# A change to a kernel

A Trainium2 kernel in raw Bass. Each change is traced through the code before it is run; then its result is given, and at the end why.

## The inputs

From the reference program:

~~~python
D_MODEL = 1024
BATCH = 1
SEQ = 256
DEPTH = 1
CHUNK = 64
Q_BLOCK = 128
D_A = D_MODEL // 2
N_A = 64
H_A = D_A // N_A
LORA_W = max(32, int(round(1.8 * D_A ** 0.5 / 32)) * 32)
LORA_A = max(32, int(round(1.8 * D_A ** 0.5 / 32)) * 32)
LORA_G = max(32, int(round(0.6 * D_A ** 0.8 / 32)) * 32)
LNX_EPS = 64e-5
D_B = D_MODEL // 2
HD_B = 64
H_B = D_B // HD_B
D_FF = ((8 * D_MODEL // 3 + 255) // 256) * 256
RMS_EPS = 1e-6
SHIFT_COLS = 3 * D_A + LORA_W + LORA_A + LORA_G
FOX_COLS = 3 * D_B + H_B
IN_COLS = SHIFT_COLS + FOX_COLS + 2 * D_MODEL
GRID_W = 64
CTX_LEN = 256
RET_HEADS = 4
RET_DK = 256
RET_DV = 512
RET_CHUNK = 128
FOURIER_GROUPS = 4
FOURIER_DG = 256
D_FF_2 = 2816
ROPE_BASE = 10000.0
EPS = 1e-6
N_MOD = 9
RET_QK = RET_HEADS * RET_DK
RET_V = RET_HEADS * RET_DV
FOURIER_W = FOURIER_GROUPS * FOURIER_DG
IN_COLS_2 = 2 * RET_QK + 2 * RET_V + FOURIER_W + 2 * D_MODEL
_drawn_inputs = setup_inputs
def setup_inputs(seed=0):
    out = dict(first_inputs(seed))
    for name, value in second_inputs(seed + 1).items():
        if name != "x":
            out[name + "_2"] = value
    return out
def setup_inputs(seed=0):
    import zlib
    import numpy as np
    out = dict(_drawn_inputs(seed))
    spreads = {}
    factors = {'rwkv_w_up': 8.0,
     'rwkv_a0': 5.093,
     'rwkv_k_k': 4.852,
     'rwkv_k_a': 3.773,
     'rwkv_lnx_g': 4.125,
     'rwkv_lnx_b': 8.0,
     'fox_q_norm': 7.586,
     'fox_k_norm': 8.0,
     'ffn2_norm': 2.987,
     'c_ctx_2': 3.62,
     'b_ada_2': 3.15,
     'norm_ffn1_2': 8.0,
     'norm_mix_2': 8.0,
     'ret_gn_w_2': 25.451,
     'norm_ffn2_2': 30.2,
     'norm_final_2': 8.094}
    for name, (base, spread) in spreads.items():
        noise = np.random.default_rng([zlib.crc32(name.encode()), seed]).standard_normal(out[name].shape)
        drawn = base * np.exp(spread * noise) if base else spread * noise
        out[name] = __import__('jax').numpy.asarray(drawn.astype(out[name].dtype))
    for name, factor in factors.items():
        out[name] = (out[name] * factor).astype(out[name].dtype)
    return out
~~~

## The kernel

This version passes the check below. Parts that the changes do not touch are left out, as marked.

~~~python
from contextlib import ExitStack
import numpy as np
import concourse.bass as bass
from concourse import mybir
F32 = mybir.dt.float32
F32R = mybir.dt.float32r
ALU = mybir.AluOpType
ACT = mybir.ActivationFunctionType
AX_X = mybir.AxisListType.X
P = 128
ROWS = 256
DM = 1024
KT = DM // P
# ... lines 14 to 20 left out
RH, RDV = 4, 512
UNIT = 2048
RING = 3
# ... lines 24 to 26 left out
PHASE = {}
def _phase(name, marks):
    PHASE[name] = len(MARKS)
# ... lines 30 to 51 left out
MARK0 = [0]
# ... lines 53 to 67 left out
NORM_H = {n: k for k, n in enumerate(("na", "nb", "nf", "nc", "ne", "ng", "nh", "ni"))}
# ... lines 69 to 77 left out
NPAR = _n
# ... lines 79 to 85 left out
def build(nc, stream, xin, params, consts, lora, bada, rope, dft, iota, out):
    with ExitStack() as ctx:
        sems = {}
        def S(name):
            if name not in sems:
                sems[name] = ctx.enter_context(nc.semaphore(name))
            return sems[name]
        def sb(name, shape, off, dt=F32):
            return nc.alloc_sbuf_tensor_at(name, shape, dt, offset=off)
# ... lines 95 to 102 left out
        A0 = CON0 + 9216
        B1, B2, C0 = HHI0 + 8192, HLO0 + 8192, XC0 + 8192
        RAW = [sb(f"RAW{i}", [P, UNIT], RAW0 + i * UNIT * 4) for i in range(RING)]
        W_HI = [sb(f"W_HI{i}", [P, UNIT], HI0 + i * UNIT * 4, F32R) for i in range(RING)]
        W_LO = [sb(f"W_LO{i}", [P, UNIT], LO0 + i * UNIT * 4, F32R) for i in range(RING)]
        H_HI = sb("H_HI", [P, 2, KT, ROWS], HHI0, F32R)
        H_LO = sb("H_LO", [P, 2, KT, ROWS], HLO0, F32R)
        XC = sb("XC", [P, 2, KT, ROWS], XC0)
        HID_HI = sb("HID_HI", [P, 2, 512], D0, F32R)
        HID_LO = sb("HID_LO", [P, 2, 512], D0 + 4096, F32R)
        SILU = sb("SILU", [P, 2, 512], D0 + 8192)
# ... lines 114 to 119 stand in the diff
        MOD = sb("MOD", [P, 72, 2], off)
        off += 576
# ... lines 122 to 127 stand in the diff
        off += 128
        LG = sb("LG", [P, 5, 8], off)
        off += 160
# ... lines 131 to 136 left out
        def par(name, i=0, n=1, rows=P):
            a = PCOLS[name][0]
            return PAR[0:rows, a + i:a + i + n]
# ... lines 140 to 193 left out
        RK = sb("RK", [P, 2, KT, ROWS], A0)
        RV = sb("RV", [P, 4, RH * RDV], A0 + 16384)
        RQ = sb("RQ", [P, KT, ROWS], A0 + 49152)
        ROPE = sb("ROPE", [P, 2, ROWS], A0 + 57344)
        RT = sb("RT", [P, 4, ROWS], A0 + 59392)
# ... lines 199 to 223 left out
        BK8 = [PS[:, i] for i in range(8)]
# ... lines 225 to 229 left out
        psum_ready = S("psum_ready")
        landed = [S(f"landed{i}") for i in range(RING)]
# ... lines 232 to 235 left out
        def split_hi(act, s, j=None, j0=0):
            if s >= NW:
                return
            u = raw(s)
            if j is None:
                act.wait_ge(landed[u % RING], 16 * (u // RING + 1))
                if s >= RING:
                    act.wait_ge(psum_ready, MARK0[s - RING + 1])
            else:
                act.wait_ge(landed[u % RING], (j - j0) * 16 + 16 * (u // RING + 1))
                act.wait_ge(psum_ready, (j - j0) * 12 + MARK0[s - RING + 1])
            nc.scalar.activation(W_HI[s % RING][:], RAW[u % RING][:], ACT.Copy).then_inc(hi_done, 1)
        def split_lo(dve, s, j=None, j0=0):
            if s >= NW:
                return
            u = raw(s)
            dve.wait_ge(hi_done, s + 1 if j is None else (j - j0) * 3 + s + 1)
            nc.vector.tensor_tensor(W_LO[s % RING][:], RAW[u % RING][:], W_HI[s % RING][:].bitcast(F32),
                                    ALU.subtract).then_inc(lo_done, 1)
        def three(acc, w_hi, w_lo, x_hi, x_lo, first, last):
            nc.tensor.matmul(acc, w_hi, x_hi, start=first, stop=False)
            nc.tensor.matmul(acc, w_hi, x_lo, start=False, stop=False)
            return nc.tensor.matmul(acc, w_lo, x_hi, start=False, stop=last)
# ... lines 259 to 265 stand in the diff
                kind, n = ORDER[u - RING]
                if kind == "w":
                    sp.wait_ge(lo_done, n + 1 if j is None else (j - j0) * 3 + n + 1)
                else:
                    sp.wait_ge(ada_used, n + 1)
            def load(u, j=None, j0=0):
# ... lines 272 to 274 left out
                sp.dma_start(RAW[u % RING][:], src).then_inc(landed[u % RING], 16)
            u = 0
            while u < NU:
# ... lines 278 to 284 left out
                    u += n // 3 * 3
                else:
                    load(u)
# ... lines 288 to 295 stand in the diff
            pool.dma_start(XC[:, 1], xin[1]).then_inc(S("ctx_in"), 16)
            pool.wait_ge(S("x_out1"), 8)
            pool.dma_start(ROPE[:], rope).then_inc(S("rope_in"), 16)
            pool.wait_ge(psum_ready, MARK0[PHASE["ret_g"]])
            pool.dma_start(IOTA[:], iota).then_inc(S("iota_in"), 16)
            pool.wait_ge(S("pv_done"), RH)
# ... lines 302 to 307 left out
        def _(pe):
            def wait_unit(s, j=None, j0=0):
                pe.wait_ge(lo_done, s + 1 if j is None else (j - j0) * 3 + s + 1)
# ... lines 311 to 315 left out
            def norm(name, tmp=NT):
                for k in range(KT):
                    norm_sum(name, k, tmp)
            def ffn(f, name, halves, h_name, then):
                n = halves * ROWS
                s0 = PHASE[name]
                rh = (lambda k: H_HI[:, 0:halves, k])
                rl = (lambda k: H_LO[:, 0:halves, k])
                def up(t, s, j=None, j0=0):
                    wait_unit(s, j, j0)
                    tt = f * FT + t
# ... lines 327 to 340 stand in the diff
                    pe.wait_ge(S("hid_lo"), a if j is None else (j - j0) * 2 + a)
                    sl = s % RING
                    for m in range(KT):
                        d = f * 88 + i * 8 + m
                        if d >= 4:
                            pe.wait_ge(S("down_added"), d - 3 if j is None else (j - j0) * 8 + d - 3)
                        for t in range(2):
                            c = (t * KT + m) * P
                            last = three(BK8[4 + m % 4][:, 0:n], W_HI[sl][:, c:c + P], W_LO[sl][:, c:c + P],
                                         HID_HI[:, t, 0:n], HID_LO[:, t, 0:n], t == 0, t == 1)
                        last.then_inc(psum_ready, 1)
                        if i == 10 and m >= 3:
                            norm_sum(then, m - 3)
                    if i == 10:
                        for k in range(5, KT):
                            norm_sum(then, k)
                up(0, s0)
                up(1, s0 + 1)
                with pe.Fori(1, 11) as j:
                    up(2, s0 + 2, j, 1)
                    down(0, s0 + 3, j, 1)
                    up(3, s0 + 4, j, 1)
                down(10, s0 + 32)
            def cols(name, banks, rhs_hi, rhs_lo, n, out_sem, kt=KT, tiles=2, first=None, behind=None):
                s0 = PHASE[name]
# ... lines 366 to 387 stand in the diff
                for q in range(n_chunks):
                    s = PHASE[name] + 2 * q
                    for half in range(2):
                        wait_unit(s + half)
                        for r, (h, r0) in enumerate(rts):
                            if half == 0 and (q * len(rts) + r) >= len(banks):
                                pe.wait_ge(S(out_sem), q * len(rts) + r - len(banks) + 1)
                            bank = BK8[banks[(q * len(rts) + r) % len(banks)]]
                            for k4 in range(4):
                                k = half * 4 + k4
                                sl = (s + half) % RING
                                c = k4 * 512
                                st, sp_ = (k == 0), (k == 7)
                                xh, xl = H_HI[:, h, k, r0:r0 + P], H_LO[:, h, k, r0:r0 + P]
# ... lines 402 to 405 left out
                            if half == 1 or r == len(rts) - 1:
                                last.then_inc(psum_ready, 1)
            ada_at = [0]
            def ada(n):
                for m in range(ada_at[0], min(ada_at[0] + n, ADA * 4)):
                    d, k, q = m // 4, m % 8, m // 8
                    u = RAW_OF[("a", d)]
                    if m == 0:
                        pe.wait_ge(S("sc_done"), 1)
                    if m % 4 == 0:
                        pe.wait_ge(landed[u % RING], 16 * (u // RING + 1))
                    z = MODR - 2 + MODR * k - 2 * q
                    last = nc.tensor.matmul(ADAP[0:MODR], SCZ[:, z:z + MODR], RAW[u % RING][:, (m % 4) * 512:(m % 4 + 1) * 512],
                                            start=(m == 0), stop=(m == ADA * 4 - 1))
                    if m % 4 == 3:
                        last.then_inc(ada_used, 1)
                ada_at[0] = min(ada_at[0] + n, ADA * 4)
            pe.wait_ge(S("con_in"), 16)
# ... lines 424 to 426 left out
            xh, xl = (lambda k: H_HI[:, 0, k]), (lambda k: H_LO[:, 0, k])
            cols("rwkv_in", [4, 5, 6, 0], xh, xl, ROWS, "pre_out", first=("norm_h", KT * NORM_H["nb"]))
            pe.wait_ge(S("pre_out"), 14)
            cols("fox_qk", [4, 5, 6, 0], xh, xl, ROWS, "fqk_out")
# ... lines 431 to 436 stand in the diff
                                        LOR[0:32, 0], start=True, stop=True)
            last.then_inc(S("lora_z"), 1)
            for i in range(IT):
# ... lines 440 to 466 left out
            pe.wait_ge(S("aa_done"), 1)
            spread(STA[:], 5, "bon")
            stat(TMP, 2, "fq")
# ... lines 470 to 476 stand in the diff
            pe.wait_ge(S("gg_done"), 1)
            for h in range(NH):
                if h >= 4 and h % 2 == 0:
# ... lines 480 to 631 left out
            cols("rwkv_proj", [0, 1, 2, 3], lambda k: YA_HI[:, k], lambda k: YA_LO[:, k], ROWS, "oa_out", kt=4, tiles=4)
            pe.wait_ge(S("yb_split"), 1)
            pe.wait_ge(S("oa_out"), 8)
# ... lines 635 to 648 stand in the diff
            rows("ret_v", 512, 4, [(0, 0), (0, P), (1, 0), (1, P)], [4, 5, 6, 7, 0, 1, 2, 3], "rv_out", 0)
            pe.wait_ge(S("rv_out"), 16)
            for h in range(RH + 1):
                if h < RH:
                    if h >= 1:
                        pe.wait_ge(S("pt_out"), h)
                    for kt in range(4):
                        half, k0 = kt // 2, (kt % 2) * P
# ... lines 657 to 679 left out
            pe.wait_ge(S("rn_done"), RH)
# ... lines 681 to 712 left out
            cols("out2", [4, 5, 0, 1], lambda k: M2_HI[:, k], lambda k: M2_LO[:, k], ROWS, "x_out2", first=("m2_split", 0),
                 behind={2: lambda: [norm_sum("ni", k) for k in range(3)], 3: lambda: [norm_sum("ni", k) for k in range(3, KT)]})
            ffn(3, "ffn4", 1, "ni", "nj")
# ... lines 716 to 721 stand in the diff
            def root(name):
                act.wait_ge(S("norm_ssq"), NORM[name] + 1)
                A(STD[:], NORM_BANK[name], ACT.Sqrt, scale=1.0 / DM, bias=par("epsr")).then_inc(S("norm_std"), 1)
            def round_rows(name, half, k, shift=None, tmp=NT):
                act.wait_ge(S("norm_t"), KT * NORM_H[name] + k + 1)
                if shift is None:
                    ins = A(H_HI[:, half, k], tmp[:, k], ACT.Copy)
                else:
                    ins = A(H_HI[:, half, k], tmp[:, k], ACT.Identity, bias=MOD[:, shift[0] + k, shift[1]:shift[1] + 1])
                ins.then_inc(S("norm_hi"), 1)
            def ffn(f, name, halves):
                n = halves * ROWS
                s0 = PHASE[name]
                def silu(t, mark, j=None, j0=0):
                    tt = f * FT + t
                    if tt >= 2:
                        act.wait_ge(S("hid_prod"), tt - 1 if j is None else (j - j0) * 2 + tt - 1)
                    act.wait_ge(psum_ready, mark if j is None else (j - j0) * 12 + mark)
                    A(SILU[:, t % 2, 0:n], BK8[2 * (t % 2)][:, 0:n], ACT.Silu).then_inc(S("silu"), 1)
                m0 = MARK0[s0]
                split_hi(act, s0 + 2)
                silu(0, m0 + 1)
                split_hi(act, s0 + 3)
                silu(1, m0 + 3)
                def body(j, j0, i):
                    s, m = s0 + 2 + 3 * (i - 1), m0 + 4 + 12 * (i - 1)
                    split_hi(act, s + 2, j, j0)
                    split_hi(act, s + 3, j, j0)
                    silu(2 * i, m + 1, j, j0)
                    split_hi(act, s + 4, j, j0)
                    silu(2 * i + 1, m + 11, j, j0)
                with act.Fori(1, 10) as j:
                    body(j, 1, 1)
# ... lines 755 to 771 stand in the diff
            for k in range(KT):
                round_rows("nb", 0, k)
            s0 = PHASE["rwkv_in"]
            m0 = MARK0[s0]
            for t in range(14):
                if t % 2 == 0:
                    split_hi(act, s0 + t // 2 + 2)
                act.wait_ge(psum_ready, m0 + t + 1)
# ... lines 780 to 782 left out
            for t in range(8):
                if t % 2 == 0:
                    split_hi(act, s0 + t // 2 + 2)
                act.wait_ge(psum_ready, m0 + t + 1)
# ... lines 787 to 791 left out
            for r in range(2):
                act.wait_ge(psum_ready, m0 + 2 + r)
# ... lines 794 to 808 left out
            A(STA[:], STA[:], ACT.Sqrt).then_inc(S("kk_rt"), 1)
            act.wait_ge(S("stat_sum"), STAT["fq"] + 1)
            act.wait_ge(S("stat_bc"), STAT["bon"] + 1)
            A(STA[:], BK8[2][0:NH, 0:ROWS], ACT.Sqrt, scale=1.0, bias=par("epsq", 0, 1, NH)).then_inc(S("fq_rt"), 1)
            act.wait_ge(S("stat_sum"), STAT["fk"] + 1)
            act.wait_ge(S("stat_bc"), STAT["fq"] + 1)
            A(STA[:], BK8[2][0:NH, 0:ROWS], ACT.Sqrt, scale=1.0 / 64, bias=par("epsr", 0, 1, NH)).then_inc(S("fk_rt"), 1)
            act.wait_ge(S("f_x"), 1)
            A(F3[:], F1[:], ACT.Abs).then_inc(S("f_act"), 1)
# ... lines 818 to 864 left out
            A(STA[:], BK8[2][0:NH, 0:ROWS], ACT.Sqrt, scale=1.0 / 64, bias=par("epsl", 0, 1, NH)).then_inc(S("var_rt"), 1)
            act.wait_ge(ada_used, ADA)
            A(MROW[:], ADAP[0:MODR], ACT.Copy).then_inc(S("mod_rows"), 1)
            for name, dst, banks, sem in (("rwkv_proj", OA, [0, 1, 2, 3], "oa_out"), ("fox_proj", OB, [4, 5, 6, 0], "ob_out")):
                s0 = PHASE[name]
                m0 = MARK0[s0]
                for t in range(8):
                    if t % 4 == 0:
# ... lines 873 to 878 stand in the diff
                for t in range(16):
                    if t in before:
                        before[t]()
                    if t % 2 == 0:
                        split_hi(act, s0 + t // 2 + 2)
                    if t >= 4:
# ... lines 885 to 908 stand in the diff
            for k in range(KT):
                square("ne", 0, k, "nd_x", k + 1)
            root("ne")
# ... lines 912 to 932 stand in the diff
            for h in range(RH):
                split_hi(act, s0 + h + 2)
# ... lines 935 to 940 stand in the diff
                split_hi(act, s0 + 2 * q + 3)
                for r in range(4):
                    act.wait_ge(psum_ready, MARK0[s0 + 2 * q + 1] + r + 1)
                    A(RV[:, r, 512 * q:512 * (q + 1)], BK8[[4, 5, 6, 7, 0, 1, 2, 3][(4 * q + r) % 8]], ACT.Copy).then_inc(S("rv_out"), 1)
            for h in range(RH + 1):
# ... lines 946 to 958 left out
                if h >= 1:
# ... lines 960 to 962 left out
                    A(RST[:, 0], BK8[7][:, 0:ROWS], ACT.Sqrt, scale=1.0 / RDV, bias=par("epsr")).then_inc(S("rvar_rt"), 1)
            s0 = PHASE["ret_g"]
            m0 = MARK0[s0]
            for t in range(16):
# ... lines 967 to 970 left out
                act.wait_ge(psum_ready, m0 + t + 1)
                A(SGG[:, t % 2], BK8[[4, 5, 6, 0][t % 4]][:, 0:ROWS], ACT.Silu).then_inc(S("rg_out"), 1)
            s0 = PHASE["four_in"]
            for q in range(2):
                split_hi(act, s0 + 2 * q + 2)
                split_hi(act, s0 + 2 * q + 3)
                for r in range(2):
                    act.wait_ge(psum_ready, MARK0[s0 + 2 * q + 1] + r + 1)
                    A(FX[:, r, 512 * q:512 * (q + 1)], BK8[2 * q + r], ACT.Copy).then_inc(S("fx_out"), 1)
            for q in range(8):
# ... lines 981 to 984 left out
                A(ZZ[:, (q // 2) % 2, q % 2, ROWS:512], BK8[4 + q % 2][:, ROWS:512], ACT.Copy, scale=-1.0).then_inc(S("zz_out"), 1)
            s0 = PHASE["ret_proj"]
            for t in range(8):
                split_hi(act, s0 + t + 2)
                act.wait_ge(psum_ready, MARK0[s0] + t + 1)
                A(OR[:, t], BK8[[2, 3, 6, 7][t % 4]][:, 0:ROWS], ACT.Copy).then_inc(S("or_out"), 1)
            s0 = PHASE["four_proj"]
            for t in range(8):
                if t % 2 == 0:
                    split_hi(act, s0 + t // 2 + 2)
                act.wait_ge(psum_ready, MARK0[s0] + t + 1)
                A(OF[:, t], BK8[[4, 5, 0, 1][t % 4]][:, 0:ROWS], ACT.Copy).then_inc(S("of_out"), 1)
# ... lines 997 to 1008 stand in the diff
        @block.vector
        def _(dve):
            V = nc.vector
            count = [0]
            def link(ins):
                count[0] += 1
                ins.then_inc(S("dve_link"), 1)
                dve.wait_ge(S("dve_link"), count[0])
            def scale(name, half, k, gain, dst, sem="norm_t"):
                V.scalar_tensor_tensor(out=dst[:, k], in0=XC[:, half, k], scalar=gain(k), in1=RSTD[:],
                                       op0=ALU.mult, op1=ALU.mult).then_inc(S(sem), 1)
            def rest(name, half, k, shift=None, tmp=NT):
                dve.wait_ge(S("norm_hi"), KT * NORM_H[name] + k + 1)
                hi = H_HI[:, half, k].bitcast(F32)
                if shift is None:
                    ins = V.tensor_tensor(H_LO[:, half, k], tmp[:, k], hi, ALU.subtract)
                else:
                    ins = V.scalar_tensor_tensor(out=H_LO[:, half, k], in0=tmp[:, k], scalar=MOD[:, shift[0] + k, shift[1]:shift[1] + 1],
                                                 in1=hi, op0=ALU.add, op1=ALU.subtract)
                ins.then_inc(S("norm_h"), 1)
            def reciprocal(name):
                dve.wait_ge(S("norm_std"), NORM[name] + 1)
                link(V.reciprocal(RSTD[:], STD[:]))
            def norm(name, half, gain, shift=None, tmp=NT):
                reciprocal(name)
                for k in range(KT + 2):
                    if k < KT:
                        scale(name, half, k, gain, tmp)
                    if k >= 2:
                        rest(name, half, k - 2, shift, tmp)
            def ffn(f, name, halves, gate):
# ... lines 1040 to 1042 left out
                def hidden(t, mark, dmark, j=None, j0=0):
# ... lines 1044 to 1046 left out
                    dve.wait_ge(psum_ready, x(mark, 12))
# ... lines 1048 to 1050 left out
                    if dmark is not None:
                        dve.wait_ge(psum_ready, x(dmark, 12))
# ... lines 1053 to 1056 left out
                def add(i, ms, mark, j=None, j0=0):
# ... lines 1058 to 1142 left out
            V.reciprocal(STA[:], STA[:]).then_inc(S("stat_st"), 1)
            dve.wait_ge(S("stat_bc"), STAT["kk"] + 1)
            link(V.tensor_tensor(KK[:], KK[:], pair(3), ALU.mult))
            dve.wait_ge(S("stat_sum"), STAT["bon"] + 1)
            V.tensor_copy(STA[:], BK8[2][0:NH, 0:ROWS]).then_inc(S("stat_st"), 1)
# ... lines 1148 to 1153 stand in the diff
                dve.wait_ge(S(f"{name}_rt"), 1)
                V.reciprocal(STA[:], STA[:]).then_inc(S("stat_st"), 1)
                dve.wait_ge(S("stat_bc"), STAT[name] + 1)
# ... lines 1157 to 1168 left out
            V.tensor_tensor(TMP[:], LS[:], SG[:], ALU.subtract).then_inc(S("ls_done"), 1)
            dve.wait_ge(S("f_act"), 3)
            link(V.tensor_tensor(F3[:], F3[:], F2[:], ALU.subtract))
            V.tensor_tensor_scan(STB[:], F4[:], F3[:], 0.0, ALU.mult, ALU.add).then_inc(S("lf_cum"), 1)
# ... lines 1173 to 1181 left out
            for h in range(NH + 1):
                if h < NH:
# ... lines 1184 to 1190 left out
                    V.tensor_tensor(SCO[:, h % 2, P:384], b[:, P:384], NCB[:, h], ALU.add).then_inc(S("sco_out"), 1)
# ... lines 1192 to 1224 left out
            for n in range(NC, 6 * NC):
                c = n % NC
                if n < 5 * NC:
                    dve.wait_ge(S("xz"), n - NC + 1)
                    V.tensor_tensor(XM[:, c], XM[:, c], heads(2 + n % 2), ALU.add).then_inc(S("x_out"), 1)
                dve.wait_ge(S("zx"), n - NC + 1)
                V.tensor_tensor(XT[:, c], XT[:, c], heads(4 + n % 2), ALU.add).then_inc(S("x_out"), 1)
# ... lines 1232 to 1239 left out
            for c in range(NC):
                dve.wait_ge(S("sa"), c + 1)
                for p in range(2):
                    V.tensor_tensor(AVR[0:CH, c].rearrange("p (i q v) -> p i q v", q=2, v=CH)[:, :, p],
                                    BK8[p][0:CH, 0:256].rearrange("p (i v) -> p i v", v=CH),
                                    UM[:, c].rearrange("p (i q) v -> p i q v", q=2)[:, :, p], ALU.add).then_inc(S("sa_out"), 1)
# ... lines 1246 to 1258 left out
            V.reciprocal(STA[:], STA[:]).then_inc(S("stat_st"), 1)
# ... lines 1260 to 1264 left out
            link(V.tensor_tensor(YY[:], YY[:], BO[:], ALU.add))
            link(V.tensor_tensor(YY[:], YY[:], GG[:], ALU.mult))
            link(V.tensor_copy(YA_HI[:], YY[:]))
# ... lines 1268 to 1276 stand in the diff
                                 ADAP[:, 0:4 * MODR].rearrange("p (j q n) -> p j q n", j=4, n=2), ALU.add))
            for g, (chunk, who, m) in enumerate(((1, 0, "m1"), (1, 1, "m1"), (4, 0, "m2"), (4, 1, "m2"), (7, 0, "m3"))):
                V.scalar_tensor_tensor(out=GAIN[:, g], in0=MOD[:, 8 * chunk:8 * chunk + 8, who], scalar=1.0, in1=par(m, 0, 8),
                                       op0=ALU.add, op1=ALU.mult)
            for g, (chunk, who, f) in enumerate(((2, 0, 0.5), (2, 1, 0.5), (5, 0, 1.0), (8, 0, 0.5))):
# ... lines 1282 to 1287 stand in the diff
                dve.wait_ge(S(ob_sem), 8)
                for m in range(KT):
                    split_lo(dve, s0 + m + 2)
# ... lines 1291 to 1301 left out
            def out_add(name, banks, gate, sem):
                s0 = PHASE[name]
                for m in range(KT):
                    if m % 2 == 0:
                        split_lo(dve, s0 + m // 2 + 2)
# ... lines 1307 to 1320 stand in the diff
            link(V.tensor_tensor(LG[:, 0], LG[:, 0], LG[:, 1], ALU.mult))
            link(V.tensor_tensor(LG[:, 1], LG[:, 0], LG[:, 0], ALU.mult))
            link(V.tensor_scalar(LG[:, 2], LG[:, 1], 1.0 / 17, None, ALU.mult))
# ... lines 1324 to 1326 left out
            link(V.tensor_scalar(LG[:, 1], par("dec", 0, 8), 0.0, None, ALU.min))
            link(V.scalar_tensor_tensor(out=LG[:, 4], in0=LG[:, 2], scalar=-2.0, in1=LG[:, 1], op0=ALU.mult, op1=ALU.add))
            link(V.tensor_scalar(LG[:, 3], LG[:, 4], -1.0, None, ALU.mult))
            for h in range(RH):
# ... lines 1331 to 1367 stand in the diff
                last = V.tensor_scalar(T2[:, kt], IOTA[:], par("jcol", kt), 0.0, ALU.subtract, ALU.min)
            link(last)
            def decay_arg(h):
                link(V.tensor_scalar(DD[:, 0:2], T1[:], LG[:, 4, h:h + 1], None, ALU.mult))
                V.scalar_tensor_tensor(out=DD[:, 0:2], in0=T2[:], scalar=LG[:, 3, 4 + h:5 + h], in1=DD[:, 0:2],
                                       op0=ALU.mult, op1=ALU.add).then_inc(S("d_arg"), 1)
            decay_arg(0)
            for h in range(RH + 1):
# ... lines 1376 to 1388 left out
                if h >= 1:
# ... lines 1390 to 1392 left out
                    V.scalar_tensor_tensor(out=ro, in0=BK8[6][:, 0:ROWS].unsqueeze(1).to_broadcast([P, 4, ROWS]), scalar=-1.0 / RDV,
                                           in1=ro, op0=ALU.mult, op1=ALU.add).then_inc(S("ro_c"), 1)
# ... lines 1395 to 1397 left out
                if h >= 1:
                    dve.wait_ge(S("rvar_rt"), h)
                    V.reciprocal(RST[:, 1], RST[:, 0]).then_inc(S("rn_rec"), 1)
                    dve.wait_ge(S("rn_rec"), h)
                    V.tensor_tensor(ro, ro, RST[:, 1].unsqueeze(1).to_broadcast([P, 4, ROWS]), ALU.mult).then_inc(S("rn_done"), 1)
            dve.wait_ge(S("rn_done"), RH)
            s0 = PHASE["ret_g"]
            for t in range(16):
# ... lines 1406 to 1412 left out
                V.tensor_tensor(R_LO[:, t], RO[:, t], R_HI[:, t].bitcast(F32), ALU.subtract).then_inc(S("r_split"), 1)
# ... lines 1414 to 1431 left out
def _tiles(w, kt=KT):
# ... lines 1433 to 1453 left out
def _stream(i):
# ... lines 1455 to 1458 left out
    s0 = r0 + 32 + 32 + 96
# ... lines 1460 to 1465 left out
    out += list(_units(_tiles(w["rwkv_proj"][0], 4), 4)) + list(_units(_tiles(w["fox_proj"][0], 4), 4))
# ... lines 1467 to 1483 left out
    ada = _row_units(w["w_ada_2"][0])
    assert len(out) == NW and len(ada) == ADA
    return np.ascontiguousarray(np.stack([out[n] if kind == "w" else ada[n] for kind, n in ORDER]))
def _params(i):
    w = {n: np.asarray(a) for n, a in i.items()}
    par = np.zeros((P, NPAR), np.float32)
# ... lines 1490 to 1545 left out
def _arrays(i):
    w = {n: np.asarray(i[n]) for n in ("x", "ctx_2", "rwkv_w_up", "rwkv_a_up", "rwkv_g_up")}
    xin = np.stack([w[n][0].T.reshape(KT, P, ROWS).transpose(1, 0, 2) for n in ("x", "ctx_2")])
# ... lines 1549 to 1564 left out
~~~

## The check

Each version is built for the chip and then run in the instruction-level simulator with its race detector on. The run must end, and the outputs must be finite and agree with the reference within bounds. A version can fail by a data race, a semaphore race, a deadlock, NaN or inf, wrong values, a read of memory that it has not written, or a refusal by the build. The simulator fills memory that was never written with NaN and refuses most reads of bytes that still belong to an earlier tile.

## Change 1, to the kernel above

~~~diff
--- before.py
+++ after.py
@@ -114,6 +114,7 @@
         PROD = sb("PROD", [P, 2, 512], D0 + 12288)
         NT = sb("NT", [P, KT, ROWS], D0 + 8192)
         NT2 = sb("NT2", [P, KT, ROWS], A0 + 47104)
+        NT3 = sb("NT3", [P, KT, ROWS], A0 + 16384)
         CON = sb("CON", [P, NCON], CON0)
         PAR = sb("PAR", [P, NPAR], CON0 + NCON * 4)
         off = (CON0 + (NCON + NPAR) * 4 + 31) // 32 * 32
@@ -122,6 +123,8 @@
         SCZ = sb("SCZ", [P, MODR * (KT + 1) - 2], off)
         off += (MODR * (KT + 1) - 2) * 4
         off = (off + 31) // 32 * 32
+        DUM = sb("DUM", [P, 1], off)
+        off += 32
         GAIN = sb("GAIN", [P, 5, 8], off)
         off += 160
         GATE = sb("GATE", [P, 4, 8], off)
@@ -259,7 +262,10 @@
         block = ctx.enter_context(nc.Block())
         @block.sync
         def _(sp):
-            sp.dma_start(XC[:, 0], xin[0]).then_inc(S("x_in"), 16)
+            sp.dma_start(PAR[:], params).then_inc(S("par_in"), 16)
+            sp.dma_start(XC[:, 0, 0:4], xin[0, :, 0:4]).then_inc(S("x_in0"), 16)
+            sp.dma_start(XC[:, 0, 4:8], xin[0, :, 4:8]).then_inc(S("x_in1"), 16)
+            sp.dma_start(CON[:, 0:256], consts[:, 0:256]).then_inc(S("con_in"), 16)
             def free_raw(u, j=None, j0=0):
                 if u < RING:
                     return
@@ -288,8 +294,8 @@
                     u += 1
         @block.gpsimd
         def _(pool):
-            pool.dma_start(CON[:], consts).then_inc(S("con_in"), 16)
-            pool.dma_start(PAR[:], params).then_inc(S("par_in"), 16)
+            pool.wait_ge(landed[0], 16)
+            pool.dma_start(CON[:, 256:], consts[:, 256:]).then_inc(S("masks_in"), 16)
             pool.dma_start(LW[:], lora).then_inc(S("lw_in"), 16)
             pool.dma_start(MOD[:], bada).then_inc(S("bada_in"), 16)
             pool.wait_ge(psum_ready, MARK0[PHASE["fox_proj"]])
@@ -327,14 +333,15 @@
                     if tt >= 2:
                         pe.wait_ge(S("hid_prod"), tt - 1 if j is None else (j - j0) * 2 + tt - 1)
                     sl = s % RING
-                    for w in range(2):
-                        acc = BK8[2 * (t % 2) + w][:, 0:n]
-                        for k in range(KT):
-                            if t == 0 and w == 0:
-                                pe.wait_ge(S("norm_h"), KT * NORM_H[h_name] + k + 1)
-                            c = (w * KT + k) * P
-                            last = three(acc, W_HI[sl][:, c:c + P], W_LO[sl][:, c:c + P], rh(k), rl(k), k == 0, k == KT - 1)
-                        last.then_inc(psum_ready, 1)
+                    for w, k in ([(w, k) for k in range(KT) for w in range(2)] if t == 0 else
+                                 [(w, k) for w in range(2) for k in range(KT)]):
+                        if t == 0 and w == 0:
+                            pe.wait_ge(S("norm_h"), KT * NORM_H[h_name] + k + 1)
+                        c = (w * KT + k) * P
+                        last = three(BK8[2 * (t % 2) + w][:, 0:n], W_HI[sl][:, c:c + P], W_LO[sl][:, c:c + P],
+                                     rh(k), rl(k), k == 0, k == KT - 1)
+                        if k == KT - 1:
+                            last.then_inc(psum_ready, 1)
                 def down(i, s, j=None, j0=0):
                     wait_unit(s, j, j0)
                     a = f * FT + 2 * i + 2
@@ -366,22 +373,22 @@
                 units = [s for s in range(s0, NW) if s < s0 + {"rwkv_in": 7, "fox_qk": 4, "rwkv_proj": 2, "fox_proj": 2,
                          "gates": 8, "out": 4, "ret_k": 4, "ret_q": 4, "ret_g": 8, "ret_proj": 8, "four_proj": 4,
                          "gates2": 8, "out2": 4}[name]]
-                tile = 0
                 for s in units:
                     wait_unit(s)
-                    for w in range(tiles):
-                        if tile >= len(banks):
+                    turns = s == s0 and first is not None
+                    for w, k in ([(w, k) for k in range(kt) for w in range(tiles)] if turns else
+                                 [(w, k) for w in range(tiles) for k in range(kt)]):
+                        tile = (s - s0) * tiles + w
+                        if k == 0 and tile >= len(banks):
                             pe.wait_ge(S(out_sem), tile - len(banks) + 1)
-                        acc = BK8[banks[tile % len(banks)]][:, 0:n]
-                        for k in range(kt):
-                            if tile == 0 and first is not None:
-                                pe.wait_ge(S(first[0]), first[1] + k + 1)
-                            c = (w * kt + k) * P
-                            sl = s % RING
-                            last = three(acc, W_HI[sl][:, c:c + P], W_LO[sl][:, c:c + P], rhs_hi(k), rhs_lo(k),
-                                         k == 0, k == kt - 1)
-                        last.then_inc(psum_ready, 1)
-                        tile += 1
+                        if turns and w == 0:
+                            pe.wait_ge(S(first[0]), first[1] + k + 1)
+                        c = (w * kt + k) * P
+                        sl = s % RING
+                        last = three(BK8[banks[tile % len(banks)]][:, 0:n], W_HI[sl][:, c:c + P], W_LO[sl][:, c:c + P],
+                                     rhs_hi(k), rhs_lo(k), k == 0, k == kt - 1)
+                        if k == kt - 1:
+                            last.then_inc(psum_ready, 1)
                     if behind is not None and s - s0 in behind:
                         behind[s - s0]()
             def rows(name, chunk, n_chunks, rts, banks, out_sem, k0):
@@ -431,6 +438,7 @@
             rows("fox_v", DA, 1, [(0, 0), (0, P)], [1, 2], "fv_out", 0)
             pe.wait_ge(S("fqk_out"), 8)
             pe.wait_ge(S("lw_in"), 16)
+            pe.wait_ge(S("masks_in"), 16)
             pe.wait_ge(S("lora_act"), 1)
             for i in range(IT):
                 last = nc.tensor.matmul(BK8[3 + i // 2][:, (i % 2) * ROWS:(i % 2 + 1) * ROWS], LW[0:32, 0, i * P:(i + 1) * P],
@@ -470,7 +478,7 @@
             spread(STA[:], 3, "fq")
             stat(TMP, 2, "fk")
             spread(STA[:], 5, "fk")
-            ada(4)
+            ada(14)
             pe.wait_ge(S("lf_cum"), 1)
             pe.wait_ge(S("fq_norm"), 1)
             pe.wait_ge(S("fk_norm"), 1)
@@ -635,14 +643,14 @@
             cols("fox_proj", [4, 5, 6, 0], lambda k: YB_HI[:, k], lambda k: YB_LO[:, k], ROWS, "ob_out", kt=4, tiles=4)
             pe.wait_ge(S("ob_out"), 8)
             pe.wait_ge(S("mod_out"), 1)
-            cols("gates", [0, 1, 2, 3], xh, xl, ROWS, "gate_out", behind={2: lambda: norm("nf", NT2)})
+            cols("gates", [0, 1, 2, 3], xh, xl, ROWS, "gate_out", behind={0: lambda: norm("nf", NT2)})
             cols("out", [4, 5, 6, 3], lambda k: M_HI[:, k], lambda k: M_LO[:, k], ROWS, "x_out1", first=("m_split", 0),
                  behind={2: lambda: [norm_sum("nc", k) for k in range(3)], 3: lambda: [norm_sum("nc", k) for k in range(3, KT)]})
             ffn(1, "ffn2", 1, "nc", "nd")
             norm("ne")
             ffn(2, "ffn3", 2, "ne", "ng")
             cols("ret_q", [4, 5, 6, 7], xh, xl, ROWS, "rq_out", first=("norm_h", KT * NORM_H["ng"]),
-                 behind={0: lambda: norm("nh", NT2)})
+                 behind={0: lambda: norm("nh", NT3)})
             cols("ret_k", [0, 1, 2, 3], lambda k: H_HI[:, :, k], lambda k: H_LO[:, :, k], 512, "rk_out", first=("norm_h", KT * NORM_H["nh"]))
             pe.wait_ge(S("rq_out"), 8)
             pe.wait_ge(S("rk_out"), 8)
@@ -716,6 +724,8 @@
         @block.scalar
         def _(act):
             A = nc.scalar.activation
+            def load_sqrt():
+                A(DUM[:], par("one"), ACT.Sqrt)
             def square(name, half, k, sem, v, tmp=NT):
                 act.wait_ge(S(sem), v)
                 A(tmp[:, k], XC[:, half, k], ACT.Square).then_inc(S("norm_sq"), 1)
@@ -755,17 +765,19 @@
                 body(None, 0, 10)
                 split_hi(act, s0 + 34)
             act.wait_ge(S("par_in"), 16)
+            load_sqrt()
+            for k in range(KT):
+                square("na", 0, k, f"x_in{k // 4}", 16)
+            root("na")
+            split_hi(act, 0)
+            for k in range(KT):
+                round_rows("na", 0, k)
+            split_hi(act, 1)
             act.wait_ge(S("scz_zero"), 1)
             A(SCZ[:, MODR - 2:].rearrange("p (k n) -> p k n", n=MODR)[:, :, 0:2],
               par("c", 0, 16).rearrange("p (k n) -> p k n", n=2), ACT.Silu).then_inc(S("sc_done"), 1)
-            for k in range(KT):
-                square("na", 0, k, "x_in", 16)
-            root("na")
-            split_hi(act, 0)
-            for k in range(KT):
-                round_rows("na", 0, k)
-            split_hi(act, 1)
             ffn(0, "ffn1", 1)
+            load_sqrt()
             for k in range(KT):
                 square("nb", 0, k, "down_added", 80 + k + 1)
             root("nb")
@@ -873,6 +885,9 @@
                         split_hi(act, s0 + t // 4 + 2)
                     act.wait_ge(psum_ready, m0 + t + 1)
                     A(dst[:, t], BK8[banks[t % 4]][:, 0:ROWS], ACT.Copy).then_inc(S(sem), 1)
+                    if name == "fox_proj" and t == 5:
+                        for k in range(KT):
+                            square("nf", 1, k, "ctx_in", 16, NT2)
             def gates(name, dst, banks, out_sem, used_sem, before={}):
                 s0 = PHASE[name]
                 m0 = MARK0[s0]
@@ -885,24 +900,21 @@
                         act.wait_ge(S(used_sem), (t - 4) // 2 + 1)
                     act.wait_ge(psum_ready, m0 + t + 1)
                     A(dst[:, t % 4], BK8[banks[t % 4]][:, 0:ROWS], ACT.Sigmoid).then_inc(S(out_sem), 1)
-            act.wait_ge(S("mod_out"), 1)
             gates("gates", SGA, [0, 1, 2, 3], "gate_out", "gate_used",
-                  before={1: lambda: [square("nf", 1, k, "ctx_in", 16, NT2) for k in range(KT)],
-                          7: lambda: root("nf"),
-                          10: lambda: [round_rows("nf", 1, k, (0, 1), NT2) for k in range(4)],
-                          12: lambda: [round_rows("nf", 1, k, (0, 1), NT2) for k in range(4, KT)]})
+                  before={3: lambda: root("nf"),
+                          6: lambda: [round_rows("nf", 1, k, (0, 1), NT2) for k in range(4)],
+                          8: lambda: [round_rows("nf", 1, k, (0, 1), NT2) for k in range(4, KT)]})
             for n in range(4):
                 split_hi(act, PHASE["out"] + n + 2)
                 if n == 3:
+                    load_sqrt()
                     for k in range(KT):
                         square("nc", 0, k, "x_out1", k + 1)
             root("nc")
             for k in range(KT):
                 round_rows("nc", 0, k)
             ffn(1, "ffn2", 1)
-            A(LG[:, 0], par("dec", 0, 8), ACT.Abs).then_inc(S("dec_a"), 1)
-            act.wait_ge(S("dec_a"), 1)
-            A(LG[:, 0], LG[:, 0], ACT.Exp, scale=-1.0).then_inc(S("dec_a"), 1)
+            load_sqrt()
             for k in range(KT):
                 square("nd", 0, k, "down_added", 168 + k + 1)
             root("nd")
@@ -912,21 +924,22 @@
             for k in range(KT):
                 round_rows("ne", 0, k, (0, 0))
             ffn(2, "ffn3", 2)
+            load_sqrt()
             for k in range(KT):
                 square("ng", 0, k, "down_added", 256 + k + 1)
             root("ng")
             for k in range(2):
-                square("nh", 1, k, "down_added", 256 + k + 1, NT2)
+                square("nh", 1, k, "down_added", 256 + k + 1, NT3)
             for k in range(KT):
                 round_rows("ng", 0, k, (24, 0))
                 if k < 6:
-                    square("nh", 1, k + 2, "down_added", 256 + k + 3, NT2)
+                    square("nh", 1, k + 2, "down_added", 256 + k + 3, NT3)
             s0 = PHASE["ret_q"]
             split_hi(act, s0 + 2)
             root("nh")
             split_hi(act, s0 + 3)
             for k in range(KT):
-                round_rows("nh", 1, k, (24, 1), NT2)
+                round_rows("nh", 1, k, (24, 1), NT3)
             split_hi(act, s0 + 4)
             split_hi(act, s0 + 5)
             s0 = PHASE["ret_k"]
@@ -935,6 +948,9 @@
                 for w in range(2):
                     act.wait_ge(S("rk_x"), 2 * h + w + 1)
                     A(RK[:, 1, 2 * h + w], BK8[(2 * h + w) % 4][:, ROWS:512], ACT.Copy).then_inc(S("rk_out"), 1)
+            A(LG[:, 0], par("dec", 0, 8), ACT.Abs).then_inc(S("dec_a"), 1)
+            act.wait_ge(S("dec_a"), 1)
+            A(LG[:, 0], LG[:, 0], ACT.Exp, scale=-1.0).then_inc(S("dec_a"), 1)
             s0 = PHASE["ret_v"]
             for q in range(4):
                 split_hi(act, s0 + 2 * q + 2)
@@ -997,12 +1013,14 @@
             gates("gates2", SG2, [2, 3, 6, 7], "gate2_out", "gate2_used")
             for s in range(PHASE["out2"], PHASE["out2"] + 4):
                 split_hi(act, s + 2)
+            load_sqrt()
             for k in range(KT):
                 square("ni", 0, k, "x_out2", k + 1)
             root("ni")
             for k in range(KT):
                 round_rows("ni", 0, k, (48, 0))
             ffn(3, "ffn4", 1)
+            load_sqrt()
             for k in range(KT):
                 square("nj", 0, k, "down_added", 344 + k + 1)
             root("nj")
@@ -1148,6 +1166,7 @@
             dve.wait_ge(S("gg_done"), 1)
             dve.wait_ge(S("stat_bc"), STAT["bon"] + 1)
             link(V.tensor_tensor(BO[:], V_, pair(5), ALU.mult))
+            dve.wait_ge(S("masks_in"), 16)
             dve.wait_ge(S("fqk_out"), 8)
             for name, X, g in (("fq", FQ, "qn"), ("fk", FK, "kn")):
                 V.tensor_tensor(TMP[:], X[:], X[:], ALU.mult).then_inc(S("stat_in"), 1)
@@ -1268,9 +1287,8 @@
             V.tensor_tensor(YA_LO[:], YY[:], YA_HI[:].bitcast(F32), ALU.subtract).then_inc(S("ya_split"), 1)
             link(V.tensor_copy(YB_HI[:], YB[:]))
             V.tensor_tensor(YB_LO[:], YB[:], YB_HI[:].bitcast(F32), ALU.subtract).then_inc(S("yb_split"), 1)
-            for name in ("rwkv_proj", "fox_proj"):
-                for u in range(2):
-                    split_lo(dve, PHASE[name] + u + 2)
+            for u in range(2):
+                split_lo(dve, PHASE["rwkv_proj"] + u + 2)
             dve.wait_ge(S("mod_tr"), 1)
             dve.wait_ge(S("bada_in"), 16)
             link(V.tensor_tensor(MOD[:].rearrange("p (q j) n -> p j q n", j=4), MOD[:].rearrange("p (q j) n -> p j q n", j=4),
@@ -1282,6 +1300,8 @@
                 last = V.tensor_scalar(GATE[:, g], MOD[:, 8 * chunk:8 * chunk + 8, who], f, None, ALU.mult)
             last.then_inc(S("mod_out"), 1)
             dve.wait_ge(S("mod_out"), 1)
+            for u in range(2):
+                split_lo(dve, PHASE["fox_proj"] + u + 2)
             def gates(name, sg, mt, oa, ob, hi, lo, out_sem, used_sem, split_sem, oa_sem, ob_sem, behind={}):
                 s0 = PHASE[name]
                 dve.wait_ge(S(oa_sem), 8)
@@ -1307,14 +1327,55 @@
                     dve.wait_ge(psum_ready, MARK0[s0] + m + 1)
                     V.scalar_tensor_tensor(out=XC[:, 0, m], in0=BK8[banks[m % 4]][:, 0:ROWS], scalar=gate(m), in1=XC[:, 0, m],
                                            op0=ALU.mult, op1=ALU.add).then_inc(S(sem), 1)
+            def scale_nf(k0, k1):
+                for k in range(k0, k1):
+                    scale("nf", 1, k, lambda k: GAIN[:, 1, k:k + 1], NT2)
+            def rest_nf(k0, k1):
+                for k in range(k0, k1):
+                    rest("nf", 1, k, (0, 1), NT2)
             gates("gates", SGA, MT, OA, OB, M_HI, M_LO, "gate_out", "gate_used", "m_split", "oa_out", "ob_out",
-                  behind={3: lambda: [reciprocal("nf")] + [scale("nf", 1, k, lambda k: GAIN[:, 1, k:k + 1], NT2) for k in range(4)],
-                          4: lambda: [scale("nf", 1, k, lambda k: GAIN[:, 1, k:k + 1], NT2) for k in range(4, KT)],
-                          5: lambda: [rest("nf", 1, k, (0, 1), NT2) for k in range(4)],
-                          6: lambda: [rest("nf", 1, k, (0, 1), NT2) for k in range(4, KT)]})
+                  behind={1: lambda: [reciprocal("nf"), scale_nf(0, 2)], 2: lambda: scale_nf(2, 5),
+                          3: lambda: [scale_nf(5, 8), rest_nf(0, 1)], 4: lambda: rest_nf(1, 4), 5: lambda: rest_nf(4, 7),
+                          6: lambda: rest_nf(7, 8)})
             out_add("out", [4, 5, 6, 3], lambda m: 1.0, "x_out1")
             norm("nc", 0, lambda k: par("n2", k))
             ffn(1, "ffn2", 1, half_)
+            reciprocal("nd")
+            for k in range(KT):
+                scale("nd", 0, k, lambda k: par("nf", k), XC[:, 0], "nd_x")
+            norm("ne", 0, lambda k: GAIN[:, 0, k:k + 1], (0, 0))
+            ffn(2, "ffn3", 2, lambda h, m: GATE[:, h, m:m + 1])
+            norm("ng", 0, lambda k: GAIN[:, 2, k:k + 1], (24, 0))
+            split_lo(dve, PHASE["ret_q"] + 2)
+            reciprocal("nh")
+            for k in range(KT):
+                scale("nh", 1, k, lambda k: GAIN[:, 3, k:k + 1], NT3)
+            split_lo(dve, PHASE["ret_q"] + 3)
+            def rotate(ps_e, ps_o, dst, h, sem):
+                link(V.tensor_tensor(RT[:, 0], ps_e, ROPE[:, 0], ALU.mult))
+                V.tensor_tensor(RT[:, 2], ps_e, ROPE[:, 1], ALU.mult).then_inc(S(sem), 1)
+                link(V.tensor_tensor(RT[:, 1], ps_o, ROPE[:, 1], ALU.mult))
+                V.tensor_tensor(RT[:, 3], ps_o, ROPE[:, 0], ALU.mult).then_inc(S(sem), 1)
+                dve.wait_ge(S(sem), 2 * h + 2)
+                V.tensor_tensor(dst[:, 2 * h], RT[:, 0], RT[:, 1], ALU.subtract)
+                link(V.tensor_tensor(dst[:, 2 * h + 1], RT[:, 2], RT[:, 3], ALU.add))
+            dve.wait_ge(S("rope_in"), 16)
+            s0 = PHASE["ret_q"]
+            for h in range(RH):
+                if h >= 2:
+                    split_lo(dve, s0 + h + 2)
+                dve.wait_ge(psum_ready, MARK0[s0] + 2 * h + 2)
+                rotate(BK8[4 + (2 * h) % 4][:, 0:ROWS], BK8[4 + (2 * h + 1) % 4][:, 0:ROWS], RQ, h, "rq_out")
+                if h == 0:
+                    for k in range(KT):
+                        rest("nh", 1, k, (24, 1), NT3)
+            s0 = PHASE["ret_k"]
+            for h in range(RH):
+                split_lo(dve, s0 + h + 2)
+                dve.wait_ge(psum_ready, MARK0[s0] + 2 * h + 2)
+                rotate(BK8[(2 * h) % 4][:, 0:ROWS], BK8[(2 * h + 1) % 4][:, 0:ROWS], RK[:, 0], h, "rk_x")
+            for s in range(PHASE["ret_v"], PHASE["ret_v"] + 8):
+                split_lo(dve, s + 2)
             dve.wait_ge(S("dec_a"), 2)
             link(V.tensor_scalar(LG[:, 1], LG[:, 0], 2.0, None, ALU.add))
             link(V.reciprocal(LG[:, 1], LG[:, 1]))
@@ -1331,37 +1392,6 @@
                 V.tensor_scalar(LB[:, h, 0:2], par("jcol", 2, 2), LG[:, 4, h:h + 1], None, ALU.mult)
                 last = V.tensor_scalar(LB[:, h, 2:4], par("jcol", 4, 2), LG[:, 4, 4 + h:5 + h], None, ALU.mult)
             link(last)
-            reciprocal("nd")
-            for k in range(KT):
-                scale("nd", 0, k, lambda k: par("nf", k), XC[:, 0], "nd_x")
-            norm("ne", 0, lambda k: GAIN[:, 0, k:k + 1], (0, 0))
-            ffn(2, "ffn3", 2, lambda h, m: GATE[:, h, m:m + 1])
-            norm("ng", 0, lambda k: GAIN[:, 2, k:k + 1], (24, 0))
-            split_lo(dve, PHASE["ret_q"] + 2)
-            norm("nh", 1, lambda k: GAIN[:, 3, k:k + 1], (24, 1), NT2)
-            split_lo(dve, PHASE["ret_q"] + 3)
-            def rotate(ps_e, ps_o, dst, h, sem):
-                link(V.tensor_tensor(RT[:, 0], ps_e, ROPE[:, 0], ALU.mult))
-                V.tensor_tensor(RT[:, 2], ps_e, ROPE[:, 1], ALU.mult).then_inc(S(sem), 1)
-                link(V.tensor_tensor(RT[:, 1], ps_o, ROPE[:, 1], ALU.mult))
-                V.tensor_tensor(RT[:, 3], ps_o, ROPE[:, 0], ALU.mult).then_inc(S(sem), 1)
-                dve.wait_ge(S(sem), 2 * h + 2)
-                V.tensor_tensor(dst[:, 2 * h], RT[:, 0], RT[:, 1], ALU.subtract)
-                link(V.tensor_tensor(dst[:, 2 * h + 1], RT[:, 2], RT[:, 3], ALU.add))
-            dve.wait_ge(S("rope_in"), 16)
-            s0 = PHASE["ret_q"]
-            for h in range(RH):
-                if h >= 2:
-                    split_lo(dve, s0 + h + 2)
-                dve.wait_ge(psum_ready, MARK0[s0] + 2 * h + 2)
-                rotate(BK8[4 + (2 * h) % 4][:, 0:ROWS], BK8[4 + (2 * h + 1) % 4][:, 0:ROWS], RQ, h, "rq_out")
-            s0 = PHASE["ret_k"]
-            for h in range(RH):
-                split_lo(dve, s0 + h + 2)
-                dve.wait_ge(psum_ready, MARK0[s0] + 2 * h + 2)
-                rotate(BK8[(2 * h) % 4][:, 0:ROWS], BK8[(2 * h + 1) % 4][:, 0:ROWS], RK[:, 0], h, "rk_x")
-            for s in range(PHASE["ret_v"], PHASE["ret_v"] + 8):
-                split_lo(dve, s + 2)
             dve.wait_ge(S("iota_in"), 16)
             for kt in range(2):
                 V.tensor_scalar(T1[:, kt], IOTA[:], par("jcol", kt), 0.0, ALU.subtract, ALU.max)
~~~

### Trace

1. Hunks in order.
- Buffers: `NT3` at A0+16384, 8192 bytes a partition; `DUM`, 32 bytes, shifts the small buffers after it.
- sync: `PAR`, `XC[:, 0]` in two halves (`x_in0`, `x_in1`) and `CON[:, 0:256]` (`con_in`).
- gpsimd: waits `landed[0]`, then loads the rest of CON (`masks_in`).
- PE: `up` for t=0, and the first unit of a `cols` with `first`, alternate two banks by k; `masks_in` wait; `ada(14)`; norm nf moves behind gates unit 0; nh uses NT3.
- ACT: `load_sqrt`; SCZ later; nf squares inside fox_proj at t=5; gates trips moved to 3/6/8; `mod_out` wait gone; `dec_a` chain after ret_k.
- DVE: `masks_in` wait; fox_proj splits after `mod_out`; nf pieces at m=1..6; nh rests after the first rotate; LG/LB work after ret_v.

2. Startup loads. `par_in`, `x_in0`, `x_in1`, `con_in` each have one DMA worth 16, so no count mixes. ACT waits `par_in`, then reads x with `f"x_in{k // 4}"`: k=0..3 use half 0, k=4..7 half 1, matching the slices. DVE's `scale` reads XC only after `norm_std`, which follows all eight squares. No printed wait on the old `x_in` remains.

3. Can `pool.wait_ge(landed[0], 16)` be met by different increments? Unit 0 gives 16. Unit 3 uses the same slot, but its load waits `lo_done` >= 1, which follows `split_hi(0)`, which itself waited for 16. Only unit 0 can meet it. The Trainium skill's DMA page says only the full 16 means landed, and two DMAs in flight on one semaphore are the danger; here they are not in flight together.

4. Who reads CON beyond column 256 before `masks_in`? PE waits it before the lora matmuls, so `stat` and `spread` come later. DVE waits it before the fq loop, and earlier DVE work after `stat_bc` for kk is already behind PE's wait. Norm sums before that need the early columns; the column table is left out, as is any read in lines 1058 to 1142. Nothing printed contradicts the split.

5. `DUM` and `par("one")`. The `A(DUM[:], par("one"), ACT.Sqrt)` operands are [P, 1] in SBUF, legal on ScalarE, after `par_in`. Nobody reads DUM; repeated writes come from one in-order engine, with completed semaphore round trips between them. The PCOLS table is left out, so the name "one" cannot be seen. A0 = CON0 + 9216 caps the small area; NCON and NPAR are left out, so no total can be formed for the 32 bytes.

6. Interleaved accumulation. For t=0: (w0,k0),(w1,k0),...,(w0,k7),(w1,k7). Banks 0 and 1 differ, so each `start` clears its own bank's bits, as the PSUM page's zero region requires. The first `last.then_inc` is w=0 at k=7, the second w=1; ACT's `m0 + 1` still names bank 0. `pe.wait_ge(norm_h, ... + k + 1)` runs at w=0, ahead of both uses of k. In `cols`, tile = (s-s0)*tiles + w gives 0,1 then 2,3, as the counter did; the `out_sem` wait is at k=0 of each tile.

7. Does the second bank now get written while still read? It starts after the first `first` count instead of the eighth.
- ffn: `hid_prod` covers older hidden reads; `norm_h` 1 follows `root`, the norm bank's reader.
- rwkv_in, bank 5: the nb squares wait `down_added` 88.
- ret_q: ng waits through 264, all of ffn3.
- ret_k, bank 1: ffn3's last `down` waited `hid_lo`, after the up banks were read.
- out, bank 5: PE waited `ob_out` 8.
- out2, bank 5: DVE's gates2 waits its `ob_sem` for 8 before `m2_split` 1, presumably `of_out`, whose call is left out.
Each is ordered by a count that precedes the first matmul.

8. `ada(14)`. m advances 14 and `ada_at` carries the remainder; `m % 4 == 0` waits landed, `m % 4 == 3` releases the unit. Later calls clamp at ADA*4, so `ada_used` still totals ADA. A wait for a unit behind unconsumed weights could hang, if a split that the unit's load waits for itself waits for PE to consume them; ORDER is left out, so only that possibility is noted. No PE-side weight consumption is printed between this call and the long attention section.

9. nf squares at fox_proj t=5. NT2 is A0+47104 to 55296. `ctx_in` is released by `MARK0[PHASE["fox_proj"]]`, already reached, so ACT waits at most for the load to land. PE may still read `YB_HI`/`YB_LO` for tiles 6 and 7; their addresses are in left-out lines. OA, OB and MT must already be apart from NT2, since the old squares were held in NT2 while they were live. MROW's transposes precede rwkv_proj on PE if `mod_tr` comes there, and DVE's YB reads precede `yb_split`. An overlap with YB is the open point; none is shown.

10. Lost `mod_out` wait on ACT. `round_rows` with shift reads MOD after `norm_t`; DVE issues nf `scale` after its own `mod_out` wait. SGA writes wait `psum_ready` of gates, issued after PE's `mod_out` wait. This closes.

11. Deadlock around gates. PE runs unit 0, then norm nf, whose squares exist. ACT t=3: `root`. DVE after m=1: reciprocal, scales 0,1; after m=2 (needs t=4,5): scales 2,3,4. ACT t=6 needs scales 0..3: present. After m=3 (t=6,7): scales 5..7, rest 0. ACT t=8 needs 4..7: present. Rest 1..3 after m=4, 4..6 after m=5, 7 after m=6. Calling each piece before its m body also makes no cycle. Total: 8 scales, 8 rests.

12. fox_proj splits later. The rwkv_proj loop makes units rp+2, rp+3, exactly fox_proj 0 and 1, so PE can finish fox_proj. The delayed pair are gates 0 and 1, needed after `mod_out`, which PE itself waits for. `mod_tr` is made in left-out lines.

13. nh. RQ spans A0+49152 to 57344 and overlaps NT2; the first rotate now writes RQ before the nh rests, hence NT3, A0+16384 to 24576. That is `RV[:, 0]`. RV's first write waits ret_v's `psum_ready`; PE reached it past ret_k, which waited `norm_h` nh 8, so all NT3 reads ended. Scales overwrite squares only after `norm_std`, hence after PE's sums. H half 1 is untouched by ret_q.

14. Does rest-after-rotate hang? Rotate h=0 needs `MARK0[ret_q]` + 2, two tiles of unit 0, free of nh. ACT's `split_hi(s0 + 3)` needs unit 0 only; its nh rounds need `norm_t`, issued before DVE's `split_lo(s0 + 3)`. Rests then find `norm_hi`; tile 4 needs `rq_out` 1, given by rotate 0. DVE's `split_lo(s0 + 4)` follows ACT's rounds. No cycle.

15. LG and LB. ACT's Abs and Exp follow ret_k's last copy; DVE waits `dec_a` 2 only after all ret_v `split_lo`, so PE cannot starve. `link(last)` ends LB before `decay_arg(0)` raises `d_arg`. ACT's readers sit in lines 946 to 958; a read behind `d_arg` is covered, and an unguarded one is not printed.

16. The forecast is a pass. The riskiest new access is the nf squares into NT2 during fox_proj, open only over hidden YB addresses; NT3 over RV is closed by ret_k's `norm_h` wait. Remaining risk lies in left-out tables: "one", ORDER, CON columns, LB readers.

Verdict before the run: it passes the check (chance of passing: 80 in 100).

### Result

The version passed the check.

## Why change 1 passed

A near version read memory that it had not written, or went out of bounds:

~~~text
RuntimeError: Attempt to read data for sbuf tensor NT2_66 (id: 23) accessed memory that's potentially conflicting with
  - RQ_132 (line 94, 
~~~

From that version to this one:

~~~diff
--- before.py
+++ after.py
@@ -115,4 +115,5 @@
         NT = sb("NT", [P, KT, ROWS], D0 + 8192)
         NT2 = sb("NT2", [P, KT, ROWS], A0 + 47104)
+        NT3 = sb("NT3", [P, KT, ROWS], A0 + 16384)
         CON = sb("CON", [P, NCON], CON0)
         PAR = sb("PAR", [P, NPAR], CON0 + NCON * 4)
@@ -650,5 +651,5 @@
             ffn(2, "ffn3", 2, "ne", "ng")
             cols("ret_q", [4, 5, 6, 7], xh, xl, ROWS, "rq_out", first=("norm_h", KT * NORM_H["ng"]),
-                 behind={0: lambda: norm("nh", NT2)})
+                 behind={0: lambda: norm("nh", NT3)})
             cols("ret_k", [0, 1, 2, 3], lambda k: H_HI[:, :, k], lambda k: H_LO[:, :, k], 512, "rk_out", first=("norm_h", KT * NORM_H["nh"]))
             pe.wait_ge(S("rq_out"), 8)
@@ -929,9 +930,9 @@
             root("ng")
             for k in range(2):
-                square("nh", 1, k, "down_added", 256 + k + 1, NT2)
+                square("nh", 1, k, "down_added", 256 + k + 1, NT3)
             for k in range(KT):
                 round_rows("ng", 0, k, (24, 0))
                 if k < 6:
-                    square("nh", 1, k + 2, "down_added", 256 + k + 3, NT2)
+                    square("nh", 1, k + 2, "down_added", 256 + k + 3, NT3)
             s0 = PHASE["ret_q"]
             split_hi(act, s0 + 2)
@@ -939,5 +940,5 @@
             split_hi(act, s0 + 3)
             for k in range(KT):
-                round_rows("nh", 1, k, (24, 1), NT2)
+                round_rows("nh", 1, k, (24, 1), NT3)
             split_hi(act, s0 + 4)
             split_hi(act, s0 + 5)
@@ -1349,5 +1350,5 @@
             reciprocal("nh")
             for k in range(KT):
-                scale("nh", 1, k, lambda k: GAIN[:, 3, k:k + 1], NT2)
+                scale("nh", 1, k, lambda k: GAIN[:, 3, k:k + 1], NT3)
             split_lo(dve, PHASE["ret_q"] + 3)
             def rotate(ps_e, ps_o, dst, h, sem):
@@ -1368,5 +1369,5 @@
                 if h == 0:
                     for k in range(KT):
-                        rest("nh", 1, k, (24, 1), NT2)
+                        rest("nh", 1, k, (24, 1), NT3)
             s0 = PHASE["ret_k"]
             for h in range(RH):
~~~

`NT2` starts at A0+47104 and ends at A0+55296; `RQ` starts at A0+49152. Each k slice is 1024 bytes, so slices 2 to 7 of `NT2` lie over `RQ`. This change issues `rotate(..., RQ, h, "rq_out")` for h=0 before the eight `rest("nh", ...)` calls. That rotate writes `RQ` slices 0 and 1, A0+49152 to A0+51200, the bytes of `NT2` slices 2 and 3. In the near version the rests then read `NT2`, and the message names that pair of buffers: a read of `NT2` conflicting with `RQ`. It does not name the reading instruction; ACT's `round_rows("nh", ...)` also reads `NT2`, and the first rotate does not wait for it. The deciding rule is the checker's refusal of bytes taken by another tensor; on a chip the rests of slices 2 and 3 would take rotated q values as input (not run).

The line that keeps the version right is `NT3 = sb("NT3", [P, KT, ROWS], A0 + 16384)`, used by squares, sums, rounds, scales and rests alike. `NT3` lies over `RV[:, 0]`, after `RK` ends. `RV` is first written behind ret_v's `psum_ready`; PE gets there only after ret_k waited for all eight nh counts of `norm_h`. In the kernel before the change, the full `norm("nh", ..., NT2)` came before the first rotate on the same engine, and each `rest` had waited for its `norm_hi` count, so ACT's rounds had read `NT2` too.

The trace in hindsight. The forecast was right. Step 13 decided it: `RQ` overlaps `NT2`, "hence NT3", and ret_k's `norm_h` wait protects `RV`. Steps 4, 5, 8, 9, 12 and 15 rested partly on left-out lines: CON columns, the name "one", ORDER, the `YB_HI` and `YB_LO` addresses, `mod_tr` and the `LB` readers. Step 7 guessed the semaphore behind gates2. Step 13 did not ask what else had lived at A0+16384 before the nh squares. The pass settles these for the simulator; it settles nothing about the chip.

To carry over. When a write is moved ahead of the last reads of a temporary, compare the byte ranges of the two buffers; if the temporary is relocated, check the first write of the buffer now beneath it and the wait that orders it after those reads.
